# A change to a kernel

A Trainium2 kernel in Tile. Each change is traced through the code before it is run; then its result is given, and at the end why.

## The inputs

From the reference program:

~~~python
D_MODEL = 1024
BATCH = 1
SEQ = 2048
DEPTH = 1
CHUNK = 64
Q_BLOCK = 128
N_MIXERS = 2
EPS = 1e-6
NEG_INF = -1e30
N_MEM = 256
MEM_HEADS = 4
MEM_HEAD_DIM = 64
MEM_WIDTH = MEM_HEADS * MEM_HEAD_DIM
POOL_WINDOWS = (2, 4, 8, 16)
POOL_GROUPS = len(POOL_WINDOWS)
POOL_GROUP_DIM = 192
POOL_WIDTH = POOL_GROUPS * POOL_GROUP_DIM
MLA_HEADS = 6
QK_NOPE = 128
QK_ROPE = 64
V_HEAD = 128
Q_LORA = 384
KV_LORA = 256
MLA_WIDTH = MLA_HEADS * V_HEAD
ROPE_THETA = 10000.0
MIX_WIDTH = POOL_WIDTH + MEM_WIDTH
POOL_IN = POOL_WIDTH + MEM_WIDTH + MIX_WIDTH
MLA_IN = Q_LORA + KV_LORA + QK_ROPE + MEM_WIDTH + MIX_WIDTH
N_POOL_LAYERS = (DEPTH + N_MIXERS - 1) // N_MIXERS
N_MLA_LAYERS = DEPTH // N_MIXERS
kernel_name = "hybrid_pool_mla_memory_trunk"
_drawn_inputs = setup_inputs
def setup_inputs(seed: int = 0) -> dict:
    key = jax.random.key(seed)
    ks = jax.random.split(key, 20)
    f32 = jnp.float32
    def nrm(k, shape, fan_in):
        return jax.random.normal(k, shape, f32) * (fan_in ** -0.5)
    def gain(k, shape):
        return 1.0 + 0.02 * jax.random.normal(k, shape, f32)
    x = jax.random.normal(ks[0], (BATCH, SEQ, D_MODEL), f32)
    mem = jax.random.normal(ks[1], (BATCH, N_MEM, D_MODEL), f32)
    start = jax.random.randint(ks[2], (BATCH, 1), 0, 4096, dtype=jnp.int32)
    positions = (start + jnp.arange(SEQ, dtype=jnp.int32)[None, :]).astype(jnp.int32)
    return {
        "x": x,
        "mem": mem,
        "positions": positions,
        "norm_g": gain(ks[3], (DEPTH, D_MODEL)),
        "mem_norm_g": gain(ks[4], (D_MODEL,)),
        "w_mem_kv": nrm(ks[5], (DEPTH, D_MODEL, 2 * MEM_WIDTH), D_MODEL),
        "w_out": nrm(ks[6], (DEPTH, MIX_WIDTH, D_MODEL), MIX_WIDTH),
        "pool_w_in": nrm(ks[7], (N_POOL_LAYERS, D_MODEL, POOL_IN), D_MODEL),
        "pool_w_group": nrm(ks[8], (N_POOL_LAYERS, POOL_GROUPS, POOL_GROUP_DIM, POOL_GROUP_DIM), POOL_GROUP_DIM),
        "pool_scale": gain(ks[9], (N_POOL_LAYERS, POOL_WIDTH)),
        "mla_w_in": nrm(ks[10], (N_MLA_LAYERS, D_MODEL, MLA_IN), D_MODEL),
        "mla_q_norm_g": gain(ks[11], (N_MLA_LAYERS, Q_LORA)),
        "mla_w_uq": nrm(ks[12], (N_MLA_LAYERS, Q_LORA, MLA_HEADS * (QK_NOPE + QK_ROPE)), Q_LORA),
        "mla_kv_norm_g": gain(ks[13], (N_MLA_LAYERS, KV_LORA)),
        "mla_w_ukv": nrm(ks[14], (N_MLA_LAYERS, KV_LORA, MLA_HEADS * (QK_NOPE + V_HEAD)), KV_LORA),
        "final_norm_g": gain(ks[15], (D_MODEL,)),
    }
def setup_inputs(seed=0):
    import zlib
    import numpy as np
    out = dict(_drawn_inputs(seed))
    spreads = {}
    factors = {'norm_g': 5.063, 'mem_norm_g': 27.433, 'pool_scale': 21.235, 'final_norm_g': 8.17}
    for name, (base, spread) in spreads.items():
        noise = np.random.default_rng([zlib.crc32(name.encode()), seed]).standard_normal(out[name].shape)
        drawn = base * np.exp(spread * noise) if base else spread * noise
        out[name] = __import__('jax').numpy.asarray(drawn.astype(out[name].dtype))
    for name, factor in factors.items():
        out[name] = (out[name] * factor).astype(out[name].dtype)
    return out
~~~

## The kernel

This version passes the check below. Lines that stand in the diff are not repeated here, as marked.

~~~python
from contextlib import ExitStack
import concourse.bass as bass
import concourse.tile as tile
from concourse import mybir
from concourse.masks import make_identity
from concourse._compat import with_exitstack
F32 = mybir.dt.float32
F32R = mybir.dt.float32r
BF16 = mybir.dt.bfloat16
AF = mybir.ActivationFunctionType
ALU = mybir.AluOpType
AX = mybir.AxisListType
P = 128
D = 1024
S = 2048
KT = D // P
KH = KT // 2
BT = 512
NB = S // BT
QT = BT // P
NMEM = 256
GD = 192
NJ = 6
WINDOWS = (2, 4, 8, 16)
HALO = 16
EPS = 1e-6
N = HALO + BT
def _cast(nc, eng, hi, src):
    if eng == "pool":
        return nc.gpsimd.tensor_scalar(hi, src, 1.0, 1.0, ALU.mult, ALU.mult)
    if eng == "act":
        return nc.scalar.copy(hi, src)
    return nc.vector.tensor_copy(hi, src)
def _split(nc, hi, lo, src, hi_eng, lo_eng="dve"):
    _cast(nc, hi_eng, hi, src)
    e = nc.gpsimd if lo_eng == "pool" else nc.vector
    return e.tensor_tensor(out=lo, in0=src, in1=hi.bitcast(F32), op=ALU.subtract)
def _mm3(nc, ps, ahi, alo, bhi, blo, start, stop, **kw):
    nc.tensor.matmul(ps, lhsT=ahi, rhs=bhi, start=start, stop=False, **kw)
    nc.tensor.matmul(ps, lhsT=ahi, rhs=blo, start=False, stop=False, **kw)
    nc.tensor.matmul(ps, lhsT=alo, rhs=bhi, start=False, stop=stop, **kw)
@with_exitstack
def trunk(ctx, tc, x, xT, mem, memT, norm_g, mem_norm_g, w_mem, w_out, w_in, w_uT, w_g, p_scale, final_g,
          cinv, out):
    nc = tc.nc
    sp = nc.sync
    pool = lambda name, bufs, **kw: ctx.enter_context(tc.tile_pool(name=name, bufs=bufs, **kw))
    const = pool("const", 1)
    sl = pool("sl", 1)
    raw = pool("raw", 4)
    st = pool("st", 2)
    ch = pool("ch", 4)
    zw = pool("zw", 4)
    up = pool("up", 2)
    sgp = pool("sgp", 2)
    att = pool("att", 2)
    small = pool("small", 4)
    ps_mm = pool("ps_mm", 4, space=bass.MemoryType.PSUM)
    ps_s = pool("ps_s", 2, space=bass.MemoryType.PSUM)
    ps_t = pool("ps_t", 2, space=bass.MemoryType.PSUM)
    dram = pool("dram", 1, space=bass.MemoryType.DRAM)
    def raw_tile(shape=(P, D)):
        return raw.tile(list(shape), F32, name="raw")
    def slot(n, shape=(P, KH, BT), dt=F32R):
        return sl.tile(list(shape), dt, name=f"x{n}")
    def zz(shape, dt=F32):
        n = 1
        for v in shape[1:]:
            n *= v
        t = zw.tile([P, HALO + D], dt, name="zz")[:, :n]
        if len(shape) == 3:
            t = t.rearrange("p (a b) -> p a b", a=shape[1])
        return t
    def long_tiles():
        return [att.tile([P, D], F32, name=n, **({} if n == "mq" else {"bufs": 1})) for n in ("mq", "mq", "pth", "ptl")]
    def sub(eng, o, a, b):
        return eng.tensor_tensor(out=o, in0=a, in1=b, op=ALU.subtract)
    def add(eng, o, a, b):
        return eng.tensor_tensor(out=o, in0=a, in1=b, op=ALU.add)
    zeros = up.tile([P, BT], F32, name="u")
# ... lines 81 to 101 stand in the diff
            if i % 2 == 0:
                t = slot(slots[i // 2], (P, 2, D), F32)
            rows.append(t[:, i % 2, :])
            how(out=rows[i], in_=x[b * BT + i * P:b * BT + (i + 1) * P, :])
        return rows
    def load_columns(b, slots):
        halves = [slot(n, dt=F32) for n in slots]
        for kh in range(2):
            for k in range(0, KH, 2):
                load(out=halves[kh][:, k:k + 2, :], in_=xT[b, :, kh * KH + k:kh * KH + k + 2, :])
        return halves
    def load_tile(w, how=sp.dma_start):
# ... lines 114 to 123 stand in the diff
        how(out=r2, in_=w2)
        return r1, r2
    gx = const.tile([P, KT], F32, name="gx")
    nc.scalar.dma_start(out=gx, in_=norm_g)
    gm = const.tile([P, KT], F32, name="gm")
    nc.scalar.dma_start(out=gm, in_=mem_norm_g)
    psc = const.tile([P, NJ], F32, name="psc")
    nc.scalar.dma_start(out=psc, in_=p_scale.rearrange("(j p) -> p j", p=P))
    ident = const.tile([P, P], F32, name="ident")
    make_identity(nc, ident)
    half = const.tile([P, QT], F32, name="half")
    nc.vector.memset(half, -0.5)
    halo = const.tile([P, NJ, HALO], F32, name="halo")
    nc.vector.memset(halo, 0.0)
    ci = const.tile([P, NJ, HALO], F32, name="ci")
    def rstd_of(ssq, n):
        v = small.tile([P, QT], F32, name="var")
        nc.vector.tensor_scalar(v[:, :n], ssq, 1.0 / D, EPS, ALU.mult, ALU.add)
# ... lines 142 to 156 stand in the diff
    def squares(rows):
        ss = small.tile([P, QT], F32, name="ss")
        for t in range(QT):
# ... lines 160 to 185 stand in the diff
            sp.dma_start(out=rb[a], in_=rows[a].rearrange("t p -> (t p)").rearrange("(o f) -> o f", o=1)
                         .broadcast_to([P, BT]))
        r = []
        for kk in (k, k + KH):
            rt = raw_tile((P, 2, BT))
            sp.dma_start(out=rt, in_=xT[2 * s:2 * s + 2, :, kk, :].rearrange("b p t -> p b t"))
            for a in range(2):
                nc.vector.scalar_tensor_tensor(out=rt[:, a, :], in0=rt[:, a, :], scalar=gx[:, kk:kk + 1],
                                               in1=rb[a], op0=ALU.mult, op1=ALU.mult)
            r.append(rt)
        t = raw_tile((P, 2, BT))
        t4 = rb[0]
        b11, b12, b21, b22 = r[0][:, 0, :], r[0][:, 1, :], r[1][:, 0, :], r[1][:, 1, :]
        t1, t2 = t[:, 0, :], t[:, 1, :]
        combine(b11, b12, b21, b22, t1, t2, t4)
        forms = {1: b11, 2: b21, 3: b22, 4: t4, 5: t1, 6: t2, 7: b12}
        for p, v in forms.items():
            if p in X:
                _split(nc, X[p][0][:, k, :], X[p][1][:, k, :], v, "act")
            else:
                nc.gpsimd.dma_start(out=xs_d[k, :, AT[p], :], in_=v)
    def x_slots(ps):
        return {p: tuple(slot(n) for n in PLACE[p]) for p in ps}
    def x_later(p):
        X = x_slots((p,))[p]
        for k in range(0, KH, 2):
            rt = zz((P, 2, BT))
            sp.dma_start(out=rt, in_=xs_d[k:k + 2, :, AT[p], :].rearrange("k p t -> p k t"))
            for kk in range(2):
                _split(nc, X[0][:, k + kk, :], X[1][:, k + kk, :], rt[:, kk, :], "act")
# ... lines 216 to 222 stand in the diff
            r = slice(64 * l, 64 * l + 64)
# ... lines 224 to 260 stand in the diff
                k = 4 * c + kk
                g = gm[:, k:k + 1]
                nc.scalar.mul(mh[c][:, kk, :], mt[:, kk, :], g)
                nc.vector.scalar_tensor_tensor(out=ml[c][:, kk, :], in0=mt[:, kk, :], scalar=g,
# ... lines 265 to 274 stand in the diff
                xh, xl = mh[k // 4][:, k % 4, :], ml[k // 4][:, k % 4, :]
                for p in range(2):
                    w = slice(p * P, (p + 1) * P)
                    _mm3(nc, pk[p], hi[:, w], lo[:, w], xh, xl, k == 0, k == KT - 1)
                for t in range(2):
# ... lines 280 to 288 stand in the diff
            kf = att.tile([P, NMEM], F32, name="pr")
            nc.vector.tensor_tensor(out=kf, in0=pk[p], in1=rmb, op=ALU.mult)
# ... lines 291 to 298 stand in the diff
            src = vf.rearrange("p (a h d) -> p a h d", a=2, h=2)
            for h in range(2):
                hi, lo = slice(64 * h, 64 * h + 64), slice(64 - 64 * h, 128 - 64 * h)
                _split(nc, vhl[:, t, :, h, hi], vhl[:, t, :, h, lo], src[:, :, h, :], "act")
    def chunk(src, hi_eng, shape=(P, BT), lo_eng="dve"):
        hi = ch.tile(list(shape), F32R, name="wh")
        lo = ch.tile(list(shape), F32R, name="wl")
        _split(nc, hi, lo, src, hi_eng, lo_eng)
        return hi, lo
    br_d = [dram.tile([NJ, P, 2, BT], F32, name=f"br_d{s}") for s in range(2)]
    g_d = [dram.tile([8, P, 2, BT], F32, name=f"g_d{s}") for s in range(2)]
    o_d = [dram.tile([2, P, 2, BT], F32, name=f"o_d{s}") for s in range(2)]
    q_d = [dram.tile([2, 2, P, 2, BT], F32, name=f"q_d{s}") for s in range(2)]
    def group(X, pair, take, between):
        r1, r2 = pair
        a11, a12, a21, a22 = r1[:, :KH], r1[:, KH:], r2[:, :KH], r2[:, KH:]
        s1, s2 = (st.tile([P, KH, P], F32, name="s") for _ in range(2))
        g = nc.vector
        add(g, s1, a21, a22)
        sub(g, s2, s1, a11)
        sub(g, a21, a11, a21)
        forms = {1: a11, 2: a12, 3: a12, 4: a22, 5: s1, 6: s2, 7: a21}
        bank = {}
        def product(p, onto=None):
            hi, lo = chunk(forms[p], "act", (P, KH, P))
            ps = bank[p] = bank[onto] if onto else ps_mm.tile([P, BT], F32, name="mm")
            for k in range(KH):
                _mm3(nc, ps, hi[:, k, :], lo[:, k, :], X[p][0][:, k, :], X[p][1][:, k, :], k == 0 and not onto,
                     k == KH - 1, skip_group_check=onto is not None)
            between()
            return ps
        p1 = product(1)
        u2 = up.tile([P, BT], F32, name="u")
# ... lines 332 to 374 stand in the diff
        return take
    def take_pool(s, j0):
        zs = {}
        left = {}
        def windows(j, z):
            g0, g1 = (P * j) // GD, (P * j + 64) // GD
            nc.gpsimd.tensor_copy(z[:, :HALO], halo[:, j, :])
            if s == 0:
                nc.gpsimd.tensor_copy(halo[:, j, :], z[:, D:])
            gates = []
            for a in range(2):
                gates.append(sgp.tile([P, BT], F32, name="sg"))
                sp.dma_start(out=gates[a], in_=g_d[s][j, :, a, :])
            prev, off, sums = z, 0, {}
            for g in range(g1 + 1):
                step = 1 << g
                cur = zz((P, HALO + D))
                rows = slice(0, P) if g <= g0 else slice(64, P)
                o = off + step
                for c0, c1 in ((o, N), (N, HALO + D)):
                    nc.gpsimd.tensor_tensor(out=cur[rows, c0:c1], in0=prev[rows, c0:c1],
                                            in1=prev[rows, c0 - step:c1 - step], op=ALU.add)
                prev, off = cur, o
                sums[g] = cur
            yt = sums[g1][:, HALO:]
            for g, rr in ([(g0, slice(0, P))] if g0 == g1 else [(g0, slice(0, 64)), (g1, slice(64, P))]):
                if s == 0:
                    e = small.tile([P, HALO], F32, name="edge")
                    nc.vector.tensor_tensor(out=e[rr], in0=sums[g][rr, HALO:2 * HALO], in1=ci[rr, j, :], op=ALU.mult)
                nc.vector.scalar_tensor_tensor(out=yt[rr], in0=sums[g][rr, HALO:], scalar=1.0 / WINDOWS[g],
                                               in1=z[rr, HALO:], op0=ALU.mult, op1=ALU.subtract)
                if s == 0:
                    nc.vector.tensor_tensor(out=yt[rr, :HALO], in0=e[rr], in1=z[rr, HALO:2 * HALO], op=ALU.subtract)
            for a in range(2):
                v = yt[:, a * BT:(a + 1) * BT]
# ... lines 410 to 416 stand in the diff
            v = zs[i][:, HALO + a * BT:HALO + (a + 1) * BT]
# ... lines 418 to 424 stand in the diff
        return take
    class Attention:
        def __init__(self, s):
            self.s = s
            self.probs, self.pts, self.mq = {}, {}, {}
            self.n = 0
        def where(self, i):
            ap, t = divmod(i, QT)
            return ap // 2, ap % 2, t
        def scores(self, i):
            a, p, t = self.where(i)
            if t == 0:
                mq = self.mq[a, p] = att.tile([P, 2, BT], F32R, name="mq")
                for h in range(2):
                    r, o = slice(64 * h, 64 * h + 64), slice(64 - 64 * h, 128 - 64 * h)
                    sp.dma_start(out=mq[r, h, :].bitcast(F32), in_=q_d[self.s][p, 0, r, a, :])
                    sp.dma_start(out=mq[o, h, :].bitcast(F32), in_=q_d[self.s][p, 1, r, a, :])
            mq = self.mq[a, p]
            ps = ps_s.tile([P, 2, NMEM], F32, name="sc")
            for h in range(2):
                c = slice(t * P, (t + 1) * P)
                nc.tensor.matmul(ps[:, h, :], lhsT=mq[:, h, c], rhs=khi[:, p, h, :], start=True, stop=False)
                nc.tensor.matmul(ps[:, h, :], lhsT=mq[:, h, c], rhs=klo[:, p, h, :], start=False, stop=True)
            nm = small.tile([P, 2], F32, name="nm")
            nc.vector.tensor_reduce(out=nm, in_=ps, axis=AX.X, op=ALU.max, negate=True)
            pr = att.tile([P, 2, NMEM], F32, name="pr")
            su = small.tile([P, 2], F32, name="su")
            for h in range(2):
                nc.scalar.activation(out=pr[:, h, :], in_=ps[:, h, :], func=AF.Exp, bias=nm[:, h:h + 1],
                                     accum_out=su[:, h:h + 1])
            rc = small.tile([P, 2], F32, name="rc")
            nc.vector.reciprocal(rc, su)
            for h in range(2):
                nc.scalar.mul(pr[:, h, :], pr[:, h, :], rc[:, h:h + 1])
            self.probs[i] = pr
        def transposes(self, i):
            u, v = divmod(i, 2)
            if v == 0:
                self.pts[u] = tuple(att.tile([P, 4, NMEM], F32R, name=n, bufs=1) for n in ("pth", "ptl"))
            pr = self.probs.pop(i)
            ps = ps_t.tile([P, 4, P], F32, name="pt")
            for h in range(2):
                for kt in range(2):
                    nc.tensor.transpose(ps[:, 2 * h + kt, :], pr[:, h, kt * P:(kt + 1) * P], ident)
            c = slice(v * P, (v + 1) * P)
            _split(nc, self.pts[u][0][:, :, c], self.pts[u][1][:, :, c], ps, "act")
        def mix(self, u):
            a, p, t = self.where(2 * u)
            th, tl = self.pts.pop(u)
            ps = ps_s.tile([P, 2, NMEM], F32, name="sc")
            for h in range(2):
                for kt in range(2):
                    n = 2 * h + kt
                    for part in (th, tl):
                        nc.tensor.matmul(ps[:, h, :], lhsT=vhl[:, kt, p, h, :], rhs=part[:, n, :],
                                         start=kt == 0 and part is th, stop=kt == 1 and part is tl)
            pm = att.tile([P, NMEM], F32, name="pr")
            for h in range(2):
                r, o = slice(64 * h, 64 * h + 64), slice(64 - 64 * h, 128 - 64 * h)
                nc.scalar.copy(pm[r], ps[o, h, :])
                nc.vector.tensor_tensor(out=pm[r], in0=ps[r, h, :], in1=pm[r], op=ALU.add)
            sp.dma_start(out=o_d[self.s][p, :, a, t * P:t * P + NMEM], in_=pm)
        def step(self):
            n = self.n
            self.n += 1
            if n < 16:
                self.scores(n)
            if 1 <= n < 17:
                self.transposes(n - 1)
            if n >= 2 and n % 2 == 0 and n < 18:
                self.mix((n - 2) // 2)
    halves = [slice(0, BT), slice(BT, D)]
    def branch(s, e, bh, bl, tile):
        rt = tile()
        if e < NJ:
            sp.dma_start(out=rt, in_=br_d[s][e])
        else:
            sp.dma_start(out=rt, in_=o_d[s][e - NJ])
            sg = tile()
            sp.dma_start(out=sg, in_=g_d[s][e])
            for a in range(2):
                nc.vector.tensor_tensor(out=rt[:, a, :], in0=rt[:, a, :], in1=sg[:, a, :], op=ALU.mult)
        for a in range(2):
            _split(nc, bh[a, e // KH][:, e % KH, :], bl[a, e // KH][:, e % KH, :], rt[:, a, :], "act")
    def sum_sq(src, acc):
        junk = sgp.tile([P, BT], F32, name="sg")[:, :src.shape[-1]]
        nc.scalar.activation(out=junk, in_=src, func=AF.Square, accum_out=acc)
    def project_out(s, bh, bl, orders, between):
        end = s == 1
        gf = []
        for c in halves:
            gf.append(up.tile([P, BT], F32, name="u"))
            sp.dma_start(out=gf[-1], in_=final_g[c].rearrange("(o d) -> o d", o=1).broadcast_to([P, BT]))
        r0 = 2 * s * BT
        NT = 2 * QT
        hs = []
        def load_rows():
            hs.extend(long_tiles() + [zz((P, D)) for _ in range(4)])
            for t in range(NT):
                sp.dma_start(out=hs[t], in_=x[r0 + t * P:r0 + (t + 1) * P, :])
        sso = small.tile([P, 3, NT], F32, name="sso", bufs=2)
        def finish(t):
            ro = small.tile([P, 1], F32, name="rstdo")
            nc.gpsimd.tensor_tensor(out=ro, in0=sso[:, 1, t:t + 1], in1=half[:, :1], op=ALU.pow)
            for c in halves if end else [slice(0, D)]:
                h = hs[t][:, c]
                if not end:
                    for n, g in zip(halves, gf):
                        nc.vector.scalar_tensor_tensor(out=h[:, n], in0=h[:, n], scalar=ro, in1=g, op0=ALU.mult,
                                                       op1=ALU.mult)
                elif c.start:
                    nc.vector.tensor_scalar_mul(h, h, ro)
                elif t < NT - 1:
                    nc.gpsimd.tensor_scalar(h, h, ro, 1.0, ALU.mult, ALU.mult)
                else:
                    nc.scalar.mul(h, h, ro)
                store = sp if end else nc.scalar
                store.dma_start(out=out[r0 + t * P:r0 + (t + 1) * P, c], in_=h)
        for dh in range(2):
            cols = halves[dh]
            pss = [[pl.tile([P, BT], F32, name=n)] for pl, n in [(ps_mm, "mm")] * 4 + [(ps_s, "sc")] * 2 + [(ps_t, "pt")] * 2]
            for ic, c in enumerate(orders[dh]):
                wr = raw_tile((P, 2, BT))
                sp.dma_start(out=wr, in_=w_out[c, dh])
                ws = [chunk(wr[:, kk, :], "act") for kk in range(2)]
                if dh == 0 and ic == 2:
                    load_rows()
                between(dh, ic)
                rounds = [[(kk, t)] for kk in range(2) for t in range(NT)]
                if ic == 3:
                    rounds = [[(kk, t) for kk in range(2)] for t in range(NT)]
                for todo in rounds:
                    for kk, t in todo:
                        e = 2 * c + kk
                        tk = slice(t % QT * P, (t % QT + 1) * P)
                        ah, al = bh[t // QT, e // KH], bl[t // QT, e // KH]
                        _mm3(nc, pss[t][0], ah[:, e % KH, tk], al[:, e % KH, tk], ws[kk][0], ws[kk][1],
                             ic == 0 and kk == 0, ic == 3 and kk == 1)
            for t in range(NT):
                h = hs[t][:, cols]
                added = nc.vector.tensor_tensor(out=h, in0=pss[t][0], in1=h, op=ALU.add)
                acc, var = sso[:, 2, t:t + 1], sso[:, dh, t:t + 1]
                sum_sq(h, acc)
                nc.vector.tensor_scalar(var, acc, 1.0 / D, sso[:, 0, t:t + 1] if dh else EPS, ALU.mult, ALU.add)
                if end:
                    with tc.issue_after(added.ins):
                        (nc.vector if dh else nc.gpsimd).tensor_tensor(out=h, in0=h, in1=gf[dh], op=ALU.mult)
                if dh and t:
# ... lines 573 to 582 stand in the diff
            self.when = {int(start + every * i) for i in range(18)}
        def __call__(self):
            self.n += 1
            if self.n in self.when:
                self.at.step()
            for f in self.hooks.get(self.n, ()):
# ... lines 589 to 617 stand in the diff
        tile_of(0, kind, j, {a: xs[a] for a in blocks}, steps)
    for p in (5, 7, 3, 4):
        X1[p] = x_later(p)
    PAIRS = [("q", 0), ("g", 4), ("z", 4), ("g", 2), ("g", 0), ("z", 2), ("z", 0), ("g", 6)]
    NP = 7 * len(PAIRS)
    def project_in(s, X, between):
        for kind, j in PAIRS:
            pair = (w_in[0], w_in[1]) if kind == "q" else (w_in[2 + j], w_in[3 + j]) if kind == "g" else (w_z[j], w_z[j + 1])
            take = take_query(s, 0) if kind == "q" else take_gate(s, j) if kind == "g" else take_pool(s, j)
            group(X, load_pair(*pair), take, between)
    HALF = ((0, 0), (1, 0), (0, 1), (1, 1))
    places = [[PLACE[p] for p in ps] for ps in ((1, 6, 2, 5), (7, 3, 4, 1))]
    bhl = [({}, {}), ({}, {})]
    def open_half(s, hf):
        for i, (a, h) in enumerate(HALF):
            if h == hf:
                for m in range(2):
                    bhl[s][m][a, h] = slot(places[s][i][m])
    def bring(s, hf, es, by):
        if (0, hf) not in bhl[s][0]:
            open_half(s, hf)
        for e in es:
            branch(s, e, *bhl[s], lambda: (zz if by == "zz" else raw_tile)((P, 2, BT)))
    project_in(1, X1, Steps(1, 10, 2, {NP - 4: [lambda: bring(0, 0, (0, 1, 2, 3), "zz")],
                                       NP - 2: [lambda: bring(0, 1, (4, 5, 6, 7), "zz")]}))
    def some(dh, ic):
        if dh == 0 and ic > 1:
            bring(1, 0, (2 * ic - 4, 2 * ic - 3), "raw")
        elif dh and ic > 1:
            bring(1, 1, (2 * ic, 2 * ic + 1), "raw")
    for s in range(2):
        project_out(s, *bhl[s], ((0, 1, 2, 3), (0, 1, 2, 3)), some if s == 0 else lambda dh, ic: None)
def kernel(**inputs):
    import numpy as np
    import concourse.bacc as bacc
    from concourse.bass_utils import run_bass_kernel_spmd as run
    a = {k: np.asarray(v) for k, v in inputs.items()}
    c = np.ascontiguousarray
    x = c(a["x"][0])
    w_in = a["pool_w_in"][0]
    pw = NJ * P
    def tiles(w):
        return w.reshape(KT, P, -1, P).transpose(2, 1, 0, 3)
    ut = w_in[:, :pw].T.reshape(4, GD, KT, P)
    ua = ut[:, :P].transpose(2, 1, 0, 3)
    ub = ut[:, P:].reshape(2, 2 * 64, KT, P).transpose(2, 1, 0, 3)
    rows = np.arange(P)[:, None] + P * np.arange(NJ)[None, :]
    win = np.asarray(WINDOWS, np.float32)[rows // GD]
    cnt = np.minimum(np.arange(1, HALO + 1, dtype=np.float32)[None, None, :], win[:, :, None])
    args = {
        "x": x,
        "xT": c(x.reshape(NB, BT, KT, P).transpose(0, 3, 2, 1)),
        "mem": c(a["mem"][0]),
        "memT": c(a["mem"][0].reshape(NMEM, 2, 4, P).transpose(1, 3, 2, 0)),
        "norm_g": c(a["norm_g"][0].reshape(KT, P).T),
        "mem_norm_g": c(a["mem_norm_g"].reshape(KT, P).T),
        "w_mem": c(a["w_mem_kv"][0].reshape(4, 2, P, 2 * NMEM).transpose(0, 2, 1, 3)),
        "w_out": c(a["w_out"][0].reshape(4, 2, P, 2, BT).transpose(0, 3, 2, 1, 4)),
        "w_in": c(tiles(w_in[:, pw:])),
        "w_uT": c(np.concatenate([ua, ub], axis=2)),
        "w_g": c(a["pool_w_group"][0]),
        "p_scale": c(a["pool_scale"][0]),
        "final_g": c(a["final_norm_g"]),
        "cinv": (1.0 / cnt).astype(np.float32),
    }
    nc = bacc.Bacc("TRN2", target_bir_lowering=False, num_devices=1)
    aps = {k: nc.dram_tensor(f"in_{k}", v.shape, mybir.dt.from_np(v.dtype), kind="ExternalInput").ap()
           for k, v in args.items()}
    aps["out"] = nc.dram_tensor("out_y", (S, D), F32, kind="ExternalOutput").ap()
    with tile.TileContext(nc, schedule_with_timeline_sim=True) as tc:
        trunk(tc, **aps)
    r = run(nc, [{f"in_{k}": v for k, v in args.items()}], core_ids=[0])
    return r.results[0]["out_y"].reshape(1, S, D)
~~~

## The check

Each version is built for the chip and then run in the instruction-level simulator with its race detector on. The run must end, and the outputs must be finite and agree with the reference within bounds. A version can fail by a data race, a semaphore race, a deadlock, NaN or inf, wrong values, a read of memory that it has not written, or a refusal by the build. The simulator fills memory that was never written with NaN and refuses most reads of bytes that still belong to an earlier tile. Tile gives a tile its slot at its first write; tiles of one tag take their slots in the order in which the code first writes them, while other ready work may be reordered; a deadlock over slots is found when the kernel is built.

## Change 1, to the kernel above

~~~diff
--- before.py
+++ after.py
@@ -81,21 +81,11 @@
     nc.gpsimd.memset(zeros, 0.0)
     zeros = zeros.bitcast(BF16)[:, :BT]
     idle = ps_t.tile([P, BT], F32, name="pt")
-    for _ in range(7):
+    for _ in range(10):
         nc.tensor.matmul(idle, lhsT=zeros[:, :P], rhs=zeros, start=True, stop=True)
     def load(**kw):
         return tc.keep_in_program_order(sp.dma_start(**kw))
     PLACE = {1: (8, 9), 6: (10, 11), 2: (12, 13), 5: (0, 1), 7: (2, 3), 3: (4, 5), 4: (6, 7)}
-    wga = raw_tile((P, 4, GD))
-    wgb = st.tile([P, 2, GD], F32, name="s")
-    wus = [t[:, :6 * P].rearrange("p (g d) -> p g d", g=6) for t in long_tiles() + [zz((P, D)) for _ in range(4)]]
-    for g in range(0, 4, 2):
-        load(out=wga[:, g:g + 2], in_=w_g[g:g + 2, 0:128, :].rearrange("g c e -> c g e"))
-        load(out=wus[0][:, g:2 + 2 * g], in_=w_uT[0, :, g:2 + 2 * g])
-    for l in range(2):
-        load(out=wgb[64 * l:64 * l + 64], in_=w_g[l::2, 128:192, :].rearrange("g c e -> c g e"))
-    for k in range(1, KT):
-        load(out=wus[k], in_=w_uT[k])
     def load_rows_of(b, slots, how):
         rows = []
         for i in range(QT):
@@ -114,10 +104,26 @@
         wr = raw_tile((P, KT, P))
         how(out=wr, in_=w)
         return wr
-    xrow = [load_rows_of(0, (8, 9), load)]
-    xcol = [load_columns(0, (12, 13))]
-    ahead = [load_tile(w_in[j], load) for j in range(2)]
-    xrow.append(load_rows_of(1, (10, 11), load))
+    def load_q(j):
+        wr = raw_tile((P, KT, P))
+        return wr, [lambda h=h: load(out=wr[:, h * KH:(h + 1) * KH], in_=w_in[j, :, h * KH:(h + 1) * KH]) for h in range(2)]
+    wq0, first = load_q(0)
+    xcol = [[slot(n, dt=F32) for n in (8, 9)]]
+    for kh in range(2):
+        first[kh]()
+        for k in range(0, KH, 2):
+            load(out=xcol[0][kh][:, k:k + 2, :], in_=xT[0, :, kh * KH + k:kh * KH + k + 2, :])
+    ahead = [wq0, load_tile(w_in[1], load)]
+    xcol.append(load_columns(1, (10, 11)))
+    xrow = [load_rows_of(0, (12, 13), load)]
+    ahead.append(load_tile(w_in[7], load))
+    xrow.append(load_rows_of(1, (8, 9), load))
+    wga = att.tile([P, D], F32, name="pth", bufs=1)[:, :4 * GD].rearrange("p (g e) -> p g e", g=4)
+    wgb = st.tile([P, 2, GD], F32, name="s")
+    load(out=wga, in_=w_g[:, 0:128, :].rearrange("g c e -> c g e"))
+    for l in range(2):
+        load(out=wgb[64 * l:64 * l + 64], in_=w_g[l::2, 128:192, :].rearrange("g c e -> c g e"))
+    mts = [att.tile([P, 4, NMEM], F32, name="mq") for _ in range(2)]
     def load_pair(w1, w2, how=sp.dma_start):
         r1, r2 = raw_tile((P, KT, P)), raw_tile((P, KT, P))
         how(out=r1, in_=w1)
@@ -142,15 +148,12 @@
         r = small.tile([P, QT], F32, name="rstd")
         nc.gpsimd.tensor_tensor(out=r[:, :n], in0=v[:, :n], in1=half[:, :n], op=ALU.pow)
         return r
-    def rows_sq(src, t, acc):
-        sp.dma_start(out=t, in_=src)
-        nc.scalar.activation(out=t, in_=t, func=AF.Square, accum_out=acc)
     def bcast_cols(r, n, dst):
-        ps = ps_mm.tile([P, BT], F32, name="mm")
+        ps = ps_t.tile([P, BT], F32, name="pt")
+        rb = sgp.tile([P, BT], F32, name="sg")[:, :n * P].rearrange("p (t f) -> p t f", t=n)
+        nc.vector.tensor_copy(rb, r[:, :n].unsqueeze(2).broadcast_to([P, n, P]))
         for t in range(n):
-            rb = small.tile([P, P], F32, name="rb", bufs=1)
-            nc.vector.tensor_copy(rb, r[:, t:t + 1].broadcast_to([P, P]))
-            nc.tensor.matmul(ps[:, t * P:(t + 1) * P], lhsT=rb, rhs=ident, start=True, stop=True)
+            nc.tensor.matmul(ps[:, t * P:(t + 1) * P], lhsT=rb[:, t, :], rhs=ident, start=True, stop=True)
         nc.vector.tensor_copy(dst, ps[:, :n * P])
     xs_d = dram.tile([KH, P, 7, BT], F32, name="xs_d")
     AT = {1: 0, 7: 1, 2: 2, 3: 3, 5: 4, 6: 5, 4: 6}
@@ -160,26 +163,26 @@
             nc.scalar.activation(out=rows[t], in_=rows[t], func=AF.Square, accum_out=ss[:, t:t + 1])
         return rstd_of(ss, QT)
     def first_block(a):
-        rb = sgp.tile([P, BT], F32, name="sg")
-        bcast_cols(squares(xrow[a]), QT, rb)
         hl = [(slot(2 * a + 4 * kh), slot(2 * a + 4 * kh + 1)) for kh in range(2)]
         for k in range(KT):
-            v = xcol[a][k // KH][:, k % KH, :]
-            nc.vector.scalar_tensor_tensor(out=v, in0=v, scalar=gx[:, k:k + 1], in1=rb, op0=ALU.mult, op1=ALU.mult)
-            _split(nc, hl[k // KH][0][:, k % KH, :], hl[k // KH][1][:, k % KH, :], v, "act")
+            v, (hi, lo) = xcol[a][k // KH][:, k % KH, :], (h[:, k % KH, :] for h in hl[k // KH])
+            nc.scalar.mul(hi, v, gx[:, k:k + 1])
+            nc.vector.scalar_tensor_tensor(out=lo, in0=v, scalar=gx[:, k:k + 1], in1=hi.bitcast(F32), op0=ALU.mult,
+                                           op1=ALU.subtract)
         return hl
+    norms = {}
+    def first_norm(a):
+        norms[a] = up.tile([P, BT], F32, name="u")
+        bcast_cols(squares(xrow[a]), QT, norms[a])
     def combine(b11, b12, b21, b22, t1, t2, t4):
         g = nc.vector
         sub(g, t1, b12, b11)
         sub(g, t2, b22, t1)
         sub(g, b12, b22, b12)
         sub(g, t4, b21, t2)
-    def row_stats(s):
-        rows = dram.tile([2, QT, P], F32, name="rows")
-        for a in range(2):
-            r = load_rows_of(2 * s + a, (10 + 2 * a, 11 + 2 * a), sp.dma_start)
-            sp.dma_start(out=rows[a].rearrange("t p -> p t"), in_=squares(r))
-        return rows
+    def row_stats(s, a, rows):
+        r = load_rows_of(2 * s + a, (10 + 2 * a, 11 + 2 * a), sp.dma_start)
+        sp.dma_start(out=rows[a].rearrange("t p -> p t"), in_=squares(r))
     def stage_forms(s, k, rows, X):
         rb = [st.tile([P, BT], F32, name="s") for _ in range(2)]
         for a in range(2):
@@ -216,7 +219,8 @@
         return X
     w_z = dram.tile([NJ, P, KT, P], F32, name="w_z")
     def fold():
-        tails = [[pl.tile([P, 2, GD], F32R, name=n) for _ in range(2)] for pl, n in ((att, "pr"), (up, "u"))]
+        low = att.tile([P, D], F32R, name="ptl", bufs=1)[:, :4 * GD].rearrange("p (a l e) -> p a l e", a=2, l=2)
+        tails = [[att.tile([P, 2, GD], F32R, name="pr") for _ in range(2)], [low[:, a] for a in range(2)]]
         for t in tails[0] + tails[1]:
             nc.vector.memset(t.bitcast(F32), 0.0)
         for l in range(2):
@@ -224,37 +228,44 @@
             for a in range(2):
                 _split(nc, tails[0][a][r, l, :], tails[1][a][r, l, :], wgb[r, a, :], "dve")
         for k in range(KT):
-            zs = wus[k].rearrange("p g d -> p (g d)")
+            wu = raw_tile((P, 6, P))
+            sp.dma_start(out=wu, in_=w_uT[k])
+            zs = wu.rearrange("p g d -> p (g d)")
             ut = ch.tile([P, 2, 2, P], F32R, name=("wh", "wl")[k % 2])
-            nc.scalar.copy(ut[:, 0], wus[k][:, 4:6, :])
-            nc.gpsimd.tensor_tensor(out=ut[:, 1], in0=wus[k][:, 4:6, :], in1=ut[:, 0].bitcast(F32), op=ALU.subtract)
+            nc.scalar.copy(ut[:, 0], wu[:, 4:6, :])
+            nc.gpsimd.tensor_tensor(out=ut[:, 1], in0=wu[:, 4:6, :], in1=ut[:, 0].bitcast(F32), op=ALU.subtract)
             pss = [ps_mm.tile([P, 2, GD], F32, name="mm") for _ in range(2)]
             for a, ps in enumerate(pss):
                 for l in range(2):
-                    nc.tensor.matmul(ps[:, l, :], lhsT=wus[k][:, 2 * a + l, :], rhs=wga[:, 2 * a + l, :], start=l == 0,
+                    nc.tensor.matmul(ps[:, l, :], lhsT=wu[:, 2 * a + l, :], rhs=wga[:, 2 * a + l, :], start=l == 0,
                                      stop=False)
                 _mm3(nc, ps, ut[:, 0, a, :], ut[:, 1, a, :], tails[0][a], tails[1][a], False, True)
             for a, ps in enumerate(pss):
                 c = slice(2 * a * GD, 2 * (a + 1) * GD)
                 nc.scalar.copy(zs[:, c], ps.rearrange("p l e -> p (l e)"))
-            nc.scalar.dma_start(out=w_z[:, :, k, :].rearrange("j p f -> p j f"), in_=wus[k])
+            sp.dma_start(out=w_z[:, :, k, :].rearrange("j p f -> p j f"), in_=wu)
     khi = const.tile([P, 2, 2, NMEM], F32R, name="khi")
     klo = const.tile([P, 2, 2, NMEM], F32R, name="klo")
     vhl = const.tile([P, 2, 2, 2, P], F32R, name="vhl")
     def long(name):
         return att.tile([P, D], F32, name=name, **({} if name == "mq" else {"bufs": 1}))
     def load_memory():
-        mts = [long("mq").rearrange("p (k n) -> p k n", k=4) for _ in range(2)]
-        wrs = [long(n) for n in ("pth", "ptl")]
         for c in range(2):
             load(out=mts[c], in_=memT[c])
-        for c in range(2):
-            load(out=wrs[c].rearrange("p (k n) -> p k n", k=2), in_=w_mem[c])
-        return mts, wrs
+        wrs = []
+        for n in (8, 9):
+            t = slot(n, (P, 2, 2, 2 * NMEM), F32)
+            for i in range(2):
+                load(out=t[:, i], in_=w_mem[len(wrs)])
+                wrs.append(t[:, i])
+        rows = [long(n) for n in ("pth", "ptl")]
+        for t in range(2):
+            load(out=rows[t], in_=mem[t * P:(t + 1) * P, :])
+        return wrs, rows
     def memory(loaded):
         mh, ml = ([zz((P, 4, NMEM), F32R) for _ in range(2)] for _ in range(2))
         ssm = small.tile([P, 2], F32, name="ssm", bufs=1)
-        mts, wrs = loaded
+        wrs, rows = loaded
         for c in range(2):
             mt = mts[c]
             for kk in range(4):
@@ -265,10 +276,7 @@
                                                in1=mh[c][:, kk, :].bitcast(F32), op0=ALU.mult, op1=ALU.subtract)
         pk = [pl.tile([P, NMEM], F32, name=n) for pl, n in ((ps_s, "sc"), (ps_t, "pt")) for _ in range(2)]
         for c in range(4):
-            if c > 1:
-                wrs.append(long("mq"))
-                sp.dma_start(out=wrs[c].rearrange("p (k n) -> p k n", k=2), in_=w_mem[c])
-            wr = wrs[c].rearrange("p (k n) -> p k n", k=2)
+            wr = wrs[c]
             for kk in range(2):
                 k = 2 * c + kk
                 hi, lo = chunk(wr[:, kk, :], "pool")
@@ -280,9 +288,9 @@
                     w = slice(t * P, (t + 1) * P)
                     _mm3(nc, pk[2 + t], xh[:, w], xl[:, w], hi[:, NMEM:], lo[:, NMEM:], k == 0, k == KT - 1)
         for t in range(2):
-            rows_sq(mem[t * P:(t + 1) * P, :], long(("pth", "ptl")[t]), ssm[:, t:t + 1])
+            nc.scalar.activation(out=rows[t], in_=rows[t], func=AF.Square, accum_out=ssm[:, t:t + 1])
         rm = rstd_of(ssm, 2)
-        rmb = up.tile([P, NMEM], F32, name="u")
+        rmb = sgp.tile([P, BT], F32, name="sg")[:, :NMEM]
         bcast_cols(rm, 2, rmb)
         nc.vector.tensor_scalar_mul(rmb, rmb, 0.125)
         for p in range(2):
@@ -291,8 +299,8 @@
             for h in range(2):
                 r, o = slice(64 * h, 64 * h + 64), slice(64 - 64 * h, 128 - 64 * h)
                 _split(nc, khi[r, p, h, :], klo[r, p, h, :], kf[r], "act")
-                nc.scalar.dma_start(out=khi[o, p, h, :].bitcast(F32), in_=khi[r, p, h, :].bitcast(F32))
-                nc.scalar.dma_start(out=klo[o, p, h, :].bitcast(F32), in_=klo[r, p, h, :].bitcast(F32))
+                nc.gpsimd.dma_start(out=khi[o, p, h, :].bitcast(F32), in_=khi[r, p, h, :].bitcast(F32))
+                nc.gpsimd.dma_start(out=klo[o, p, h, :].bitcast(F32), in_=klo[r, p, h, :].bitcast(F32))
         for t in range(2):
             vf = att.tile([P, NMEM], F32, name="pr")
             nc.vector.tensor_scalar_mul(vf, pk[2 + t], rm[:, t:t + 1])
@@ -332,43 +340,51 @@
         nc.scalar.copy(u2, p1)
         p6 = product(6)
         add(nc.vector, u2, p6, u2)
-        take(0, 0, product(2, 1), None)
+        take(0, 0, product(2, 1), None, None)
         sub(g, a12, a12, s2)
         p5 = product(5)
         u4 = up.tile([P, BT], F32, name="u")
         add(nc.vector, u4, p5, u2)
         p7 = product(7)
-        take(1, 1, p7, u4)
-        take(0, 1, product(3, 5), u2)
-        take(1, 0, product(4, 7), u2)
-    def tile_in(xs, wr, take, between):
+        take(1, 1, p7, ALU.add, u4)
+        take(0, 1, product(3, 5), ALU.add, u2)
+        take(1, 0, product(4, 7), ALU.add, u2)
+    unscaled = {0: [], 1: []}
+    def tile_in(xs, wr, ws, take, between):
         ps = {a: ps_mm.tile([P, BT], F32, name="mm") for a in xs}
         for kh in range(2):
-            hi, lo = chunk(wr[:, kh * KH:(kh + 1) * KH], "act", (P, KH, P))
+            if len(ws) <= kh:
+                ws.append(chunk(wr[:, kh * KH:(kh + 1) * KH], "act", (P, KH, P)))
+            hi, lo = ws[kh]
             for a, hl in xs.items():
                 for k in range(KH):
                     _mm3(nc, ps[a], hi[:, k, :], lo[:, k, :], hl[kh][0][:, k, :], hl[kh][1][:, k, :], k + kh == 0,
                          kh == 1 and k == KH - 1)
                 between()
         for a in xs:
-            take(0, a, ps[a], None)
+            def scaled(a=a):
+                take(0, a, ps[a], ALU.mult, norms[a])
+            if a in norms:
+                scaled()
+            else:
+                unscaled[a].append(scaled)
     def take_query(s, p0):
-        def take(i, a, ps, rest):
+        def take(i, a, ps, op, rest):
             p = p0 + i
             src = ps
             if rest is not None:
                 src = sgp.tile([P, BT], F32, name="sg")
-                add(nc.vector, src, ps, rest)
+                nc.vector.tensor_tensor(out=src, in0=ps, in1=rest, op=op)
             q = zz((P, 2, BT), F32R)
             _split(nc, q[:, 0, :], q[:, 1, :], src, "act")
             for i in range(2):
                 sp.dma_start(out=q_d[s][p, i, :, a, :], in_=q[:, i, :].bitcast(F32))
         return take
     def take_gate(s, j):
-        def take(i, a, ps, rest):
+        def take(i, a, ps, op, rest):
             sg = sgp.tile([P, BT], F32, name="sg")
             if rest is not None:
-                add(nc.vector, sg, ps, rest)
+                nc.vector.tensor_tensor(out=sg, in0=ps, in1=rest, op=op)
                 ps = sg
             nc.scalar.activation(out=sg, in_=ps, func=AF.Silu)
             nc.scalar.dma_start(out=g_d[s][j + i, :, a, :], in_=sg)
@@ -410,7 +426,7 @@
                 nc.vector.scalar_tensor_tensor(out=v, in0=v, scalar=psc[:, j:j + 1], in1=gates[a], op0=ALU.mult,
                                                op1=ALU.mult)
             sp.dma_start(out=br_d[s][j], in_=yt.rearrange("p (a t) -> p a t", a=2))
-        def take(i, a, ps, rest):
+        def take(i, a, ps, op, rest):
             if i not in zs:
                 zs[i] = zz((P, HALO + D))
                 left[i] = 2
@@ -418,7 +434,7 @@
             if rest is None:
                 nc.scalar.copy(v, ps)
             else:
-                add(nc.vector, v, ps, rest)
+                nc.vector.tensor_tensor(out=v, in0=ps, in1=rest, op=op)
             left[i] -= 1
             if not left[i]:
                 windows(j0 + i, zs[i])
@@ -573,10 +589,7 @@
                     with tc.issue_after(added.ins):
                         finish(t - 1)
         finish(NT - 1)
-    fold()
-    xa = first_block(0)
-    xcol.append(load_columns(1, (8, 9)))
-    loaded = load_memory()
+    loaded = []
     class Steps:
         def __init__(self, s, start, every, hooks):
             self.at, self.hooks, self.n = Attention(s), hooks, 0
@@ -589,29 +602,36 @@
                 f()
     def tile_of(s, kind, j, xs, between):
         if kind == "q":
-            wr = ahead.pop(0) if ahead else load_tile(w_in[j])
-            tile_in(xs, wr, take_query(s, j), between)
+            tile_in(xs, ahead[j], qws[j], take_query(s, j), between)
         elif kind == "g":
-            tile_in(xs, load_tile(w_in[2 + j]), take_gate(s, j), between)
+            tile_in(xs, ahead[2] if j == 5 else load_tile(w_in[2 + j]), [], take_gate(s, j), between)
         else:
-            tile_in(xs, load_tile(w_z[j]), take_pool(s, j), between)
+            tile_in(xs, load_tile(w_z[j]), [], take_pool(s, j), between)
+    qws = [[], []]
     state = {}
     X1 = {}
-    def stats():
-        sp.dma_start(out=ci, in_=cinv)
-        state["rows"] = row_stats(1)
+    def stats(a):
+        if not a:
+            sp.dma_start(out=ci, in_=cinv)
+            state["rows"] = dram.tile([2, QT, P], F32, name="rows")
+        row_stats(1, a, state["rows"])
     def stage(k):
         if not X1:
             X1.update(x_slots((1, 6, 2)))
         stage_forms(1, k, state["rows"], X1)
-    TILES = [("q", 0, (0,)), ("q", 1, (0,)), ("g", 5, (0, 1)), ("q", 0, (1,)), ("q", 1, (1,))]
-    TILES += [(kind, j, (0, 1)) for kind, j in (("g", 4), ("z", 5), ("g", 3), ("z", 4), ("g", 2), ("z", 3), ("g", 1), ("z", 2),
-                                                ("g", 0), ("z", 1), ("z", 0), ("g", 6), ("g", 7))]
-    hooks = {8: [lambda: memory(loaded)], 16: [stats]}
+    TILES = [("q", 0, (0,)), ("q", 1, (0,)), ("q", 0, (1,)), ("q", 1, (1,))]
+    TILES += [(kind, j, (0, 1)) for kind, j in (("g", 5), ("g", 4), ("z", 5), ("g", 3), ("z", 4), ("g", 2), ("z", 3), ("g", 1),
+                                                ("z", 2), ("g", 0), ("z", 1), ("z", 0), ("g", 6), ("g", 7))]
+    def norm(a):
+        first_norm(a)
+        for f in unscaled[a]:
+            f()
+    hooks = {7: [lambda: norm(0)], 10: [lambda: norm(1)], 12: [fold, lambda: loaded.extend(load_memory())],
+             17: [lambda: memory(loaded)], 18: [lambda: stats(0)], 21: [lambda: stats(1)]}
     for k in range(KH):
-        hooks[24 + 7 * k] = [lambda k=k: stage(k)]
-    steps = Steps(0, 18, 2.5, hooks)
-    xs = {0: xa}
+        hooks[25 + 7 * k] = [lambda k=k: stage(k)]
+    steps = Steps(0, 20, 2.5, hooks)
+    xs = {0: first_block(0)}
     for kind, j, blocks in TILES:
         if 1 in blocks and 1 not in xs:
             xs[1] = first_block(1)
~~~

### Trace

1. The diff, hunk by hunk.
   - Prologue: the warm-up matmuls go from 7 to 10, still into `idle` (tag "pt"). The early loads of `wga`, `wgb` and `wus` go.
   - Loads: `load_q` fills a "raw" tile in two halves. `xcol[0]` moves to x8/x9, `xcol[1]` to x10/x11, `xrow[0]` to x12/x13, `xrow[1]` to x8/x9. `ahead` has three raw tiles. `wga` becomes a view of "pth", and `mts` takes two "mq" tiles.
   - `bcast_cols`: PSUM moves from `ps_mm` "mm" to `ps_t` "pt", and the broadcast operand from "rb" to an "sg" tile.
   - `first_block` drops the row factor. `first_norm` keeps it in `norms[a]` (tag "u").
   - `row_stats` is done per block. `fold` takes tails from "pr" and "ptl" and streams `wu` through "raw".
   - `load_memory` puts `w_mem` in x8/x9 and the `mem` rows in "pth"/"ptl". `memory` uses these, with `rmb` in "sg". The half copies move to the gpsimd queue.
   - `take` gains `op`, `tile_in` gains cached chunks `ws`, and `unscaled` defers evacuation.
   - Tail: tile order and hook numbers change.

2. Warm-up and first loads. `idle` is one "pt" tile rewritten 10 times by PE in queue order, from `zeros`. `load_q(0)` gives halves [P, 4, 128] of `w_in[0]`, each written before any chunk. Slot x8 as (P, KH, BT) holds 2048 words, and (P, 2, D) also holds 2048. Legal.

3. Does `xrow[1]` in x8/x9 block itself, since its load is coded before `first_block(0)` reads `xcol[0]` there? The load waits for the release of `xcol[0]`, whose readers are `nc.scalar.mul(hi, v, gx...)` and the vector subtract. They need only `xcol[0]`, `gx` (scalar queue) and slots x0, x1, x4, x5. None of these sits behind the waiting load, so no cycle forms there.

4. Hook counts by hand. Each one-block tile calls `between()` twice and each two-block tile four times: q0(0) 1,2; q1(0) 3,4; q0(1) 5,6; q1(1) 7,8; g5 9 to 12; g4 13 to 16; z5 17 to 20; g3 21 to 24; z4 25 to 28. Four "mm" banks are open through the q tiles. At 7, `norm(0)` evacuates two, so g5 can open two at 9. At 10, `norm(1)` evacuates the other two. `scaled(a=a)` binds its block, while `ps` and `take` are locals of the call. After 10 both norms exist.

5. Does the scale keep its meaning? The output is [feature, token], and `norms[a]` repeats a token's rstd over all partitions, so multiplying at evacuation equals scaling the columns before. In `first_block`, `lo` is v*g - hi with `hi` from ACT rounded to F32R; one multiply rounding is shared. Values hold.

6. Chunk slots. `qws[0]` and `qws[1]` hold two chunks each, which is 4 "wh" and 4 "wl", exactly `ch`'s 4. They free after q0(1) and q1(1), before g5's first chunk. "u": `zeros` frees after warm-up, and `norms[0]`, `norms[1]` then hold both slots until g7; `fold` and `memory` no longer use "u", and `group` comes later. This closes.

7. `fold` at 12. `low` is 768 words of "ptl", viewed a=2, l=2, e=192, memset before the partial splits. `wga` has 768 words of "pth". Each trip opens two "mm" tiles while g5 holds two; g5's evacuation does not depend on `fold`. At 12, `load_memory` refills x8/x9 once `squares(xrow[1])` is done, and "pth"/"ptl" after `fold` releases them. `wrs` has four [P, 2, 512] views, matching `w_mem[c]`.

8. `memory` at 17, PSUM by hand. `pk = [... for pl, n in ((ps_s, "sc"), (ps_t, "pt")) for _ in range(2)]` gives pk[0], pk[1] in "sc" and pk[2], pk[3] in "pt". `ps_t = pool("ps_t", 2, ...)` has two slots, so pk[2] and pk[3], both written in the c loop, fill the tag.
   Then `bcast_cols(rm, 2, rmb)` runs `ps = ps_t.tile([P, BT], F32, name="pt")`, a third "pt" tile. Before the change this was `ps_mm` "mm". Its first matmul needs the release of pk[2] or pk[3].

9. Who releases pk[2]? Its only reader is `nc.vector.tensor_scalar_mul(vf, pk[2 + t], rm[:, t:t + 1])`. This needs `rm`, available without the broadcast. Could the scheduler then run it early? Its output `vf` is an `att` "pr" tile, and in code order the "pr" tiles here are kf(p=0), kf(p=1), vf(0), vf(1). Tiles of one tag are first written in code order, so vf(0) follows kf(0) and kf(1).
   kf is written by `tensor_tensor(out=kf, in0=pk[p], in1=rmb, ...)`, and `rmb` is the copy out of the third "pt" tile. The chain closes: the third "pt" tile needs pk[2]'s release, which needs vf(0), which needs kf(0), which needs `rmb`, which needs that third tile.

10. Does anything break the ring? `pk[3]` is read only by vf(1), which is later still. A second "pr" slot does not help, since the order of first writes binds, not the count. The pt tiles of `first_norm` at 7 and 10 were evacuated by their copy and do not matter. Attention's "pt" and "pr" tiles start no earlier than step 20, later in code.

11. Remaining places, briefly. In `bcast_cols` for `rmb`, the "sg" tile `rb` is written first and `rmb` second, two slots, which fits. The copies of `khi` halves on the gpsimd queue are ordinary tracked DMAs. `stats(0)` uses x10/x11 after `first_block(1)`, `stats(1)` uses x12/x13 after `norm(0)`, and `stage` takes x8 to x13 after `memory`.

12. Weighing. The early hooks, closures, scaling and slot reuse hold. The two-slot "pt" tag, filled by pk[2] and pk[3] and asked for a third tile before either can be read, is a cycle on every schedule that keeps a tag's order of first writes. It is expected to be reported as a slot deadlock when the kernel is built, before any value is computed.

Verdict before the run: it deadlocks (chance of passing: 4 in 100).

### Result

The version deadlocked.

~~~text
DeadlockException: Deadlock detected!
Tile mq_1730 (needed by I-1731, InstDMACopy from kernel.py::456) is waiting for a slot of tag 'mq' (without tag= or offset=, a tile's tag is its name) of pool 'att' (bufs=2); all of that tag's slots are held by mq_1368, mq_994.
Tile pt_897 (needed by I-900, InstMatmult from kernel.py::156) is waiting for a slot of tag 'pt' (without tag= or offset=, a tile's tag is its name) of pool 'ps_t' (bufs=2); all of that tag's slots are held by pt_760, pt_761.
Tile mm_1499 (needed by I-1505, InstMatmult from kernel.py::39) is waiting for a slot of tag 'mm' (without tag= or offset=, a tile's tag is its name) of pool 'ps_mm' (bufs=4); all of that tag's slots are held by mm_1044, mm_1045, mm_1338, mm_1339.
Tile wh_1784 (needed by I-1786, InstTensorCopy from kernel.py::32) is waiting for a slot of tag 'wh' (without tag= or offset=, a tile's tag is its name) of pool 'ch' (bufs=4); all of that tag's slots are held by wh_1501, wh_1529, wh_1623, wh_1675.
Tile raw_1967 (needed by I-1968, InstTensorTensor from kernel.py::77) is waiting for a slot of tag 'raw' (without tag= or offset=, a tile's tag is its name) of pool 'raw' (bufs=4); all of that tag's slots are held by raw_1780, raw_1886, raw_1959, raw_1963.
If the tiles on a line above must be live at the same time, raise bufs= for their tag or give some of them another tag.
  line 707, in kernel: with tile.TileContext(nc, schedule_with_timeline_sim=True) as tc:
~~~

## Trying a fix

Steps 8 to 10 found this ring. In the message, `pt_897` is the broadcast tile of `memory`, asked for by `I-900`, and `pt_760` and `pt_761` are `pk[2]` and `pk[3]`. That broadcast needs a bank outside `ps_t`; at hook 7 "mm" is full, so `first_norm` must keep "pt".

~~~diff
--- before.py
+++ after.py
@@ -149,6 +149,6 @@
         nc.gpsimd.tensor_tensor(out=r[:, :n], in0=v[:, :n], in1=half[:, :n], op=ALU.pow)
         return r
-    def bcast_cols(r, n, dst):
-        ps = ps_t.tile([P, BT], F32, name="pt")
+    def bcast_cols(r, n, dst, pl=ps_t, name="pt"):
+        ps = pl.tile([P, BT], F32, name=name)
         rb = sgp.tile([P, BT], F32, name="sg")[:, :n * P].rearrange("p (t f) -> p t f", t=n)
         nc.vector.tensor_copy(rb, r[:, :n].unsqueeze(2).broadcast_to([P, n, P]))
@@ -292,5 +292,5 @@
         rm = rstd_of(ssm, 2)
         rmb = sgp.tile([P, BT], F32, name="sg")[:, :NMEM]
-        bcast_cols(rm, 2, rmb)
+        bcast_cols(rm, 2, rmb, ps_mm, "mm")
         nc.vector.tensor_scalar_mul(rmb, rmb, 0.125)
         for p in range(2):
~~~

At hook 17 tile z5 holds one of the four "mm" banks, and g4's two are evacuated without `memory`, so the broadcast finds a bank. Then `rmb`, both `kf` tiles and both `vf` tiles follow, and `pk[2]` and `pk[3]` are released. The waits on mq, mm, wh and raw look like work queued behind this ring. The remaining risk is a second slot cycle, or a value fault in the many rewired loads, that the first deadlock hid. Chance of passing: 84 in 100.

The patched version passed the check.

The run confirms that moving the broadcast of `memory` to "mm" cures the fault, and that no second slot deadlock lay behind it; the patched version was not run on a chip. The patch gives up the move to "pt" for this one call. One word of the try is too strong: `first_norm` "must keep "pt"". Hook 7 rules out "mm", but "sc" is still unused there and would also do.

## Why change 1 failed

A helper's bank must come from a tag with a slot that can become free without the helper's result. The rule follows from the slot counts and from the code order of a tag's first writes. Before the change `bcast_cols` took its bank from `ps_mm`, so all four tiles of `pk` could stay open across the broadcast in `memory`. The build's message shows that the ring was met.

On a chip. The build stops while the instructions are being ordered, so no program exists and nothing reaches a chip.

The trace in hindsight. Steps 8 and 9 decided it, and the message's "pt" line matches them.

Step 6 holds: `norms[0]` and `norms[1]` keep both "u" slots until g7, `fold` and `memory` no longer use "u", and `group` comes later.

Step 10's "A second "pr" slot does not help" stands, since `att` already has two.

The first result settles that the hook at 17 meets the ring. It does not settle the "x" slot reuse in steps 3 and 11, which the run of the patched version supports.

To carry over. When a helper's tile is moved to another tag, in PSUM or in SBUF, count the tiles of that tag still open at every call of the helper, and check whether any open one can be released before the new tile's result exists, given the code order of the readers' own output tag.
